# A change to a kernel

A Trainium2 kernel in Tile. Each change is traced through the code before it is run; then its result is given, and at the end why.

## The inputs

From the reference program:

~~~python
D_MODEL = 1024
BATCH = 1
SEQ = 256
DEPTH = 1
HEAD_DIM = 64
N_HEADS_NA = 8
N_HEADS_DIL = 8
D_NA = N_HEADS_NA * HEAD_DIM
D_DIL = N_HEADS_DIL * HEAD_DIM
D_MIX = D_NA + D_DIL
GRID_W = 64
NA_ROWS_MAX = 8
NA_COLS = 16
DIL_CONFIGS = ((128, 1), (512, 4), (2048, 16))
Q_BLOCK = 128
PEER_HEADS = 8
PEER_NKEYS = 128
PEER_N = PEER_NKEYS * PEER_NKEYS
PEER_DKEY = 256
PEER_TOPK = 16
PEER_TOKEN_BLOCK = 128
EPS = 1e-6
kernel_name = "hybrid_na_dilated_peer_block"
_drawn_inputs = setup_inputs
def setup_inputs(seed: int = 0) -> dict:
    key = jax.random.key(seed)
    ks = jax.random.split(key, 16)
    f32 = jnp.float32
    L, D = DEPTH, D_MODEL
    def nrm(k, shape, std):
        return jax.random.normal(k, shape, f32) * std
    return {
        "x": nrm(ks[0], (BATCH, SEQ, D), 1.0),
        "c": nrm(ks[1], (BATCH, D), 1.0),
        "ada_w": nrm(ks[2], (L, D, 6 * D), 0.5 * D ** -0.5),
        "ada_b": nrm(ks[3], (L, 6 * D), 0.01),
        "norm1_g": 1.0 + nrm(ks[4], (L, D), 0.02),
        "w_in": nrm(ks[5], (L, D, 3 * D_MIX), D ** -0.5),
        "na_rpb": nrm(ks[6], (L, N_HEADS_NA, 2 * NA_ROWS_MAX - 1, 2 * NA_COLS - 1), 0.1),
        "out_norm_na_g": 1.0 + nrm(ks[7], (L, D_NA), 0.02),
        "out_norm_dil_g": 1.0 + nrm(ks[8], (L, D_DIL), 0.02),
        "w_out": nrm(ks[9], (L, D_MIX, D), D_MIX ** -0.5),
        "norm2_g": 1.0 + nrm(ks[10], (L, D), 0.02),
        "peer_wq": nrm(ks[11], (L, D, PEER_HEADS * PEER_DKEY), D ** -0.5),
        "peer_subkeys": nrm(ks[12], (L, 2, PEER_NKEYS, PEER_DKEY // 2), (PEER_DKEY // 2) ** -0.5),
        "peer_u": nrm(ks[13], (L, PEER_N, D), D ** -0.5),
        "peer_v": nrm(ks[14], (L, PEER_N, D), 1.0),
        "final_g": 1.0 + nrm(ks[15], (D,), 0.02),
    }
def setup_inputs(seed=0):
    import zlib
    import numpy as np
    out = dict(_drawn_inputs(seed))
    spreads = {}
    factors = {'norm1_g': 4.169,
     'na_rpb': 2.865,
     'out_norm_na_g': 69.623,
     'out_norm_dil_g': 71.765,
     'final_g': 23.04,
     'norm2_g': 17.964}
    for name, (base, spread) in spreads.items():
        noise = np.random.default_rng([zlib.crc32(name.encode()), seed]).standard_normal(out[name].shape)
        drawn = base * np.exp(spread * noise) if base else spread * noise
        out[name] = __import__('jax').numpy.asarray(drawn.astype(out[name].dtype))
    for name, factor in factors.items():
        out[name] = (out[name] * factor).astype(out[name].dtype)
    return out
~~~

## The kernel

This version passes the check below.

~~~python
import numpy as np
from contextlib import ExitStack
import concourse.bass as bass
import concourse.tile as tile
from concourse import mybir
F32 = mybir.dt.float32
F32R = mybir.dt.float32r
I32 = mybir.dt.int32
U32 = mybir.dt.uint32
AF = mybir.ActivationFunctionType
OP = mybir.AluOpType
AX = mybir.AxisListType
D = 1024
S = 256
HD = 64
NH = 8
NKEY = 128
TOPK = 16
NEXP = NKEY * NKEY
EPS = 1e-6
BIG = 1e30
LOW = -3e38
AHEAD = 28
BESIDE = 38
LEAD = 1
LATE = 2
E2AT = 0
GATE2 = 90
ENDLEAD = 2
LAST = 3
GIB = 8
WI = 'bbbbbbbbbbbb'
LEADS = (0, 1, 2, 2, 2, 2, 2, 2)
WARM = (3, 1)
QC = 4
WO = "bbbbbbbb"
KX = 8
CP = (4, 4, 4, 4, 4, 4, 9, 9)
NPAIR = 2
PRE = 2
KW = "cbcbcbcc"
KV = "bccc"
HEADS = ((), (), (0,), (1,), (2,), (3,), (4, 5), (6, 7), (8, 9), (10, 11), (12, 13), (14, 15), (), (), (), ())
ADA = (1, 1, 0, 1, 1, 1, 1, 1, 1, 1, 1, 1, 1, 0, 0, 0)
NP = 4
NB = [TOPK // (a + 1) for a in range(TOPK)]
START = [sum(NB[:a]) for a in range(TOPK)]
NCAND = sum(NB)
C_C, C_ADAB, C_N1, C_N2, C_ON = 0, 8, 56, 64, 72
NCOLS = 80
def body(tc, xT, cols, ada, w_in, e2, w_out, wq, sk, u, v, fg, const, dil, out, dump=None):
    nc = tc.nc
    with ExitStack() as top:
        P0 = top.enter_context(tc.tile_pool(name="p0", bufs=1))
        UN = top.enter_context(tc.tile_pool(name="units", bufs=4))
        DR = top.enter_context(tc.tile_pool(name="dr", bufs=1, space=bass.MemoryType.DRAM))
        PM = top.enter_context(tc.tile_pool(name="pm", bufs=2, space=bass.MemoryType.PSUM))
        def dmp(name, ap):
            if dump is not None and name in dump:
                nc.gpsimd.dma_start(dump[name], ap)
        def load(src):
            t = UN.tile([128, 1024], F32, tag="raw", name="raw")
            nc.sync.dma_start(t, src)
            return t
        def split(raw, eng):
            hi = UN.tile([128, 1024], F32R, tag="hi", name="hi")
            nc.scalar.activation(hi, raw, AF.Copy)
            lo = UN.tile([128, 1024], F32R, tag="lo", name="lo")
            eng.tensor_tensor(lo, raw, hi.bitcast(F32), op=OP.subtract)
            return hi, lo
        order = []
        for i in range(4):
            order += [(w_in[0, 2 * i + j], KW[2 * i + j]) for j in range(2)]
            order.insert(len(order) - (i == 3), (w_in[0, 8 + i], KV[i]))
        rest = [w_in[1, 4 * w + i] for i in range(2) for w in range(2)]
        rest += [w_in[1, 8 + i] for i in range(4)]
        rest += [w_in[1, 4 * w + i] for i in range(2, 4) for w in range(2)]
        order += list(zip(rest, WI))
        order += [(w_out[g, i], WO[4 * g + i]) for g in range(2) for i in range(4)]
        order += [(wq[i], "c" if i < QC else "b") for i in range(16)]
        order += [(u[i], "b") for i in range(AHEAD + BESIDE)]
        order += [(v[i], "c") for i in range(AHEAD + BESIDE - 1)]
        for i in range(AHEAD + BESIDE - 1, NKEY - LAST):
            order += [(u[i + 1], "c"), (v[i], "c")]
        order += [(u[i], "c") for i in range(NKEY - LAST + 1, NKEY)]
        order += [(v[i], "c") for i in range(NKEY - LAST, NKEY)]
        ready = []
        taken = [0, 0]
        lead = [0]
        def unit():
            while len(ready) <= min(taken[0] + lead[0], len(order) - 1):
                src, kind = order[len(ready)]
                taken[1] += kind == "a"
                eng = nc.gpsimd if kind == "b" or kind == "a" and taken[1] % 2 else nc.vector
                ready.append(split(load(src), eng))
            taken[0] += 1
            return ready[taken[0] - 1]
        def mm3(ps, wh, wl, ah, al, first, last):
            nc.tensor.matmul(ps, wh, ah, start=first, stop=False)
            nc.tensor.matmul(ps, wh, al, start=False, stop=False)
            return nc.tensor.matmul(ps, wl, ah, start=False, stop=last)
        def mmT(ps, hl, act):
            h = hl[0].rearrange("p (k c) -> p k c", k=8)
            l = hl[1].rearrange("p (k c) -> p k c", k=8)
            for k in range(8):
                ins = mm3(ps, h[:, k, :], l[:, k, :], act[0][:, k, :], act[1][:, k, :], k == 0, k == 7)
            return ins
        col = P0.tile([128, NCOLS], F32)
        nc.sync.dma_start(col, cols)
        cst = P0.tile([128, 320], F32)
        ident, iota, mask = cst[:, 0:128], cst[:, 128:256], cst[:, 256:320]
        ones = P0.tile([128, 128], F32)
        nc.vector.memset(ones, 1.0)
        eps = P0.tile([128, 1], F32)
        nc.vector.memset(eps, EPS)
        half = P0.tile([128, 2], F32)
        nc.vector.memset(half, -0.5)
        mod = P0.tile([128, 6, 8], F32)
        def act_tiles(name):
            return tuple(P0.tile([128, 8, S], F32R, tag="h" + x, name=name + x) for x in "hl")
        x1d = DR.tile([2, 128, D], F32)
        g2d = DR.tile([8, 128], F32)
        sild = DR.tile([1, D], F32)
        iT = P0.tile([128, S], F32)
        jT = P0.tile([128, S], F32)
        gT = P0.tile([128, S], F32)
        def rstd(m, pool):
            r = pool.tile([128, 2], F32, name="rs", bufs=2)
            rstd.ins = nc.gpsimd.tensor_tensor(r, m, half, op=OP.pow).ins
            return r
        pre2 = top.enter_context(ExitStack())
        with ExitStack() as pre:
            PP = pre.enter_context(tc.tile_pool(name="pp", bufs=2, space=bass.MemoryType.PSUM))
            A = ExitStack()
            PA = A.enter_context(tc.tile_pool(name="pa", bufs=1))
            x_s = PA.tile([128, 8, S], F32)
            sq = PA.tile([128, 8, S], F32, tag="xd", name="sq1")
            zero = PA.tile([128, 512], F32, tag="xt", name="zero", bufs=2)
            nc.gpsimd.memset(zero, 0.0)
            nc.sync.dma_start(cst, const)
            sil = PA.tile([128, 8], F32)
            nc.scalar.activation(sil, col[:, C_C:C_C + 8], AF.Exp, scale=-1.0)
            nc.vector.tensor_scalar(sil, sil, 1.0, None, op0=OP.add)
            nc.vector.reciprocal(sil, sil)
            nc.vector.tensor_mul(sil, sil, col[:, C_C:C_C + 8])
            dg8 = PA.tile([128, 8, 128], F32, tag="e2s", name="dg8")
            nc.vector.tensor_tensor(dg8, ident[:, None, :].to_broadcast([128, 8, 128]), sil[:, :, None].to_broadcast([128, 8, 128]),
                                    op=OP.mult)
            silb = PA.tile([128, D], F32)
            for i in range(2):
                ps = PP.tile([128, 512], F32, tag="acc", name="silp")
                nc.tensor.matmul(ps, ones, dg8[:, 4 * i:4 * i + 4, :].rearrange("p k c -> p (k c)"), start=True, stop=True)
                nc.scalar.activation(silb[:, i * 512:(i + 1) * 512], ps, AF.Copy)
            nc.gpsimd.dma_start(sild, silb[0:1, :])
            gain0 = {s: PA.tile([128, 8], F32, name=f"gain0{s}") for s in (1, 4)}
            gain = {s: PA.tile([128, 8], F32, name=f"gain{s}") for s in (1, 4)}
            for s in gain0:
                nc.vector.tensor_scalar(gain0[s], col[:, C_ADAB + 8 * s:C_ADAB + 8 * s + 8], 1.0, None, op0=OP.add)
            def block_sum(s, k, raw):
                m = mod[:, s, k:k + 1]
                init = 0.0 if s in gain else col[:, C_ADAB + 8 * s + k:C_ADAB + 8 * s + k + 1]
                nc.vector.tensor_tensor_reduce(raw, raw, silb, 1.0, init, OP.mult, OP.add, m)
                if s in gain:
                    c = (C_N1 if s == 1 else C_N2) + k
                    nc.vector.tensor_scalar(gain[s][:, k:k + 1], m, gain0[s][:, k:k + 1], col[:, c:c + 1], op0=OP.add, op1=OP.mult)
            def load_pair(b, step, tag, n):
                raw = PA.tile([128, 2, D], F32, tag=tag, name="araw", bufs=n)
                nc.sync.dma_start(raw, bass.AP(tensor=ada.tensor, offset=ada.offset + b * 128 * D,
                                               ap=[[D, 128], [step * 128 * D, 2], [1, D]]))
                return raw
            raws = {}
            def load_first(k):
                raws[k] = load_pair(k, 8, *(("pair", NPAIR), ("pair", NPAIR), ("oTh", 1), ("oTl", 1), ("e2s", 1))[k % 5])
            def ada_unit(s, k):
                raw = load_pair(8 * s + 2 * k, 1, "pair", NPAIR)
                for i in range(2):
                    block_sum(s, 2 * k + i, raw[:, i, :])
            def warm(n):
                for i in range(n):
                    ps = PP.tile([128, 512], F32, tag="PT", name="warm")
                    nc.tensor.matmul(ps, ones, silb[:, 0:512], start=True, stop=True)
            def x1_square(b):
                t = PA.tile([128, S], F32, tag="p", name="xsq", bufs=NP)
                nc.scalar.activation(t, x_s[:, b, :], AF.Square)
                if b == 0:
                    x1_square.sum = t
                elif b < 7:
                    nc.vector.tensor_add(x1_square.sum, x1_square.sum, t)
                return t
            def x1_copy(b0):
                for T in range(2):
                    tp = PP.tile([128, 512], F32, tag="PT", name="xp")
                    for b in range(4):
                        nc.tensor.transpose(tp[:, b * 128:(b + 1) * 128], x_s[:, b0 + b, T * 128:(T + 1) * 128], ident)
                    xt = PA.tile([128, 512], F32, tag="xt", name="xt", bufs=2)
                    nc.scalar.activation(xt, tp, AF.Copy)
                    nc.scalar.dma_start(x1d[T, :, b0 * 128:(b0 + 4) * 128], xt)
            def spread(r, pool, tag):
                dg = PA.tile([128, 2, 128], F32, tag="dg", name="dg")
                ps = pool.tile([128, 512], F32, tag=tag, name="rps")
                nc.vector.tensor_tensor(dg, ident[:, None, :].to_broadcast([128, 2, 128]), r[:, :, None].to_broadcast([128, 2, 128]),
                                        op=OP.mult)
                nc.tensor.matmul(ps[:, :S], ones, dg.rearrange("p t c -> p (t c)"), start=True, stop=True)
                return ps[:, :S]
            def mean_sq(ssq, n):
                m = PA.tile([128, 2], F32, name="ms", bufs=2)
                for T in range(2):
                    nc.scalar.activation(m[:, T:T + 1], ssq[T], AF.Identity, scale=1.0 / n, bias=eps)
                return m
            def normed(rb, k, eng):
                eng.tensor_mul(xr[:, k, :], x_s[:, k, :], rb)
            def modulate(g, sh, dst, k, dve, eng):
                gk, b = g[:, k:k + 1], mod[:, sh, k:k + 1]
                t = PA.tile([128, S], F32, tag="t8", name="t8", bufs=4)
                hi = dst[0][:, k, :]
                nc.scalar.activation(hi, xr[:, k, :], AF.Identity, scale=gk, bias=b)
                if dve:
                    nc.vector.tensor_scalar(t, xr[:, k, :], gk, b, op0=OP.mult, op1=OP.add)
                else:
                    nc.scalar.activation(t, xr[:, k, :], AF.Identity, scale=gk, bias=b)
                eng.tensor_tensor(dst[1][:, k, :], t, hi.bitcast(F32), op=OP.subtract)
            xv = xT.rearrange("p (k t) -> p k t", k=8)
            for i in range(2):
                nc.sync.dma_start(x_s[:, 4 * i:4 * i + 4, :], xv[:, 4 * i:4 * i + 4, :])
            for k in range(PRE):
                load_first(k)
            qkp = [(PM if i < 2 else PP).tile([128, 512], F32, tag="mm" if i < 2 else "PT", name="qkp") for i in range(4)]
            for t in qkp:
                nc.tensor.matmul(t, ones, zero, start=True, stop=False)
            for i in range(2):
                nc.scalar.activation(sq[:, 4 * i:4 * i + 4, :], x_s[:, 4 * i:4 * i + 4, :], AF.Square)
                nc.vector.tensor_add(sq[:, 4 * i:4 * i + 2, :], sq[:, 4 * i:4 * i + 2, :], sq[:, 4 * i + 2:4 * i + 4, :])
            nc.vector.tensor_add(sq[:, 0:2, :], sq[:, 0:2, :], sq[:, 4:6, :])
            ssq = PP.tile([128, 256], F32, tag="S", name="ssq")
            for T in range(2):
                for i in range(2):
                    nc.tensor.matmul(ssq[:, T:T + 1], sq[:, i, T * 128:(T + 1) * 128], ones[:, 0:1], start=i == 0, stop=i == 1)
            rb = PA.tile([128, S], F32)
            nc.scalar.activation(rb, spread(rstd(mean_sq([ssq[:, T:T + 1] for T in range(2)], D), PA), PP, "acc"), AF.Copy)
            xr = PA.tile([128, 8, S], F32, tag="xd", name="xr1")
            h1 = act_tiles("h1")
            q_s = [PA.tile([128, 4, S], F32, name=f"q{g}") for g in range(2)]
            k_s = [PA.tile([128, 4, S], F32, name=f"k{g}") for g in range(2)]
            v_s = [PA.tile([128, 2, 512], F32, name=f"v{g}") for g in range(2)]
            ada_left = [(s, k) for s in (2, 3, 4) for k in range(4)]
            def more_ada():
                if ada_left:
                    ada_unit(*ada_left.pop(0))
            def qk_out(g, which, b, ps):
                if which == 0:
                    nc.scalar.activation(q_s[g][:, b, :], ps, AF.Copy, scale=-HD ** -0.5)
                elif g == 0:
                    nc.vector.tensor_copy(k_s[g][:, b, :], ps)
                else:
                    nc.scalar.activation(k_s[g][:, b, :], ps, AF.Copy)
            def qk_unit(g, which, b):
                hl = unit()
                ps = PM.tile([128, 512], F32, tag="mm", name="ps")
                mmT(ps[:, :S], hl, h1)
                qk_out(g, which, b, ps[:, :S])
            def qk_slice(k, hl):
                for c in range(8):
                    if c == CP[k]:
                        next_block(k + 2)
                    cs = slice(c * 128, (c + 1) * 128)
                    ps = qkp[c // 2][:, c % 2 * S:(c % 2 + 1) * S]
                    for w, a in ((0, 0), (0, 1), (1, 0)):
                        nc.tensor.matmul(ps, hl[w][:, cs], h1[a][:, k, :], start=False, stop=k == 7 and c % 2 == 1 and w == 1)
            vps = {}
            def v_unit(g, b):
                hl = unit()
                if b == 0:
                    vps[g] = [(PM if g else PP).tile([128, 512], F32, tag="mm" if g else "acc", name="vps") for _ in range(2)]
                for kk in range(2):
                    for T in range(2):
                        a = [h1[x][:, 2 * b + kk, T * 128:(T + 1) * 128] for x in range(2)]
                        w = [hl[x][:, kk * 512:(kk + 1) * 512] for x in range(2)]
                        mm3(vps[g][T], a[0], a[1], w[0], w[1], b == 0 and kk == 0, b == 3 and kk == 1)
                if b == 3:
                    nc.scalar.activation(v_s[g][:, 0, :], vps[g][0], AF.Copy)
                    nc.vector.tensor_copy(v_s[g][:, 1, :], vps[g][1])
            osb = {}
            probs = {}
            def att_scores(g, h):
                o = (h % 2) * 64
                ri = PA.tile([128, 2], F32, tag="ri", name="ri", bufs=4)
                ps = []
                for T in range(2):
                    sp = PP.tile([128, 256], F32, tag="S", name="sp")
                    nc.tensor.matmul(sp, q_s[g][o:o + 64, h // 2, T * 128:(T + 1) * 128], k_s[g][o:o + 64, h // 2, :],
                                     start=True, stop=True)
                    if g == 0:
                        bias = e2s[:, h, 2 - 2 * T:6 - 2 * T, :].rearrange("p s k -> p (s k)")
                    else:
                        bias = dls[:, h, 128 - 128 * T:384 - 128 * T]
                    st = PA.tile([128, 256], F32, tag="st", name="st", bufs=3)
                    mn = PA.tile([128, 1], F32, tag="mn", name="mn", bufs=4)
                    nc.vector.tensor_tensor_reduce(st, sp, bias, 1.0, 3e38, OP.add, OP.min, mn)
                    p = PA.tile([128, 256], F32, tag="p", name="p", bufs=NP)
                    nc.scalar.activation(p, st, AF.Exp, scale=-1.0, bias=mn, accum_out=ri[:, T:T + 1])
                    ps.append(p)
                probs[g, h] = ps, ri
            def att_turn(g, h):
                ps, ri = probs[g, h]
                pT = PP.tile([128, 2, 2, 128], F32, tag="PT", name="pTp")
                for T in range(2):
                    for b in range(2):
                        nc.tensor.transpose(pT[:, b, T, :], ps[T][:, b * 128:(b + 1) * 128], ident)
                pts = PA.tile([128, 2, 2, 128], F32, tag="pts", name="pts", bufs=2)
                nc.scalar.activation(pts, pT, AF.Copy)
                nc.vector.reciprocal(ri, ri)
                probs[g, h] = pts, ri
            def att_values(g, h):
                pts, ri = probs.pop((g, h))
                if h == 0:
                    osb[g] = PA.tile([128, 2, 512], F32, name=f"os{g}")
                op = PP.tile([128, 2, HD], F32, tag="acc", name="op")
                for T in range(2):
                    for b in range(2):
                        nc.tensor.matmul(op[:, T, :], pts[:, b, T, :], v_s[g][:, b, h * HD:(h + 1) * HD],
                                         start=b == 0, stop=b == 1)
                nc.vector.tensor_tensor(osb[g][:, :, h * HD:(h + 1) * HD], op, ri[:, :, None].to_broadcast([128, 2, HD]),
                                        op=OP.mult)
            oT = (PA.tile([128, 8, S], F32R, tag="oTh", name="oTh"), PA.tile([128, 8, S], F32R, tag="oTl", name="oTl"))
            def att_block(g, b):
                tp = PP.tile([128, 512], F32, tag="PT", name="tp")
                for T in range(2):
                    nc.tensor.transpose(tp[:, T * 128:(T + 1) * 128], osb[g][:, T, b * 128:(b + 1) * 128], ident)
                gn = col[:, C_ON + 4 * g + b:C_ON + 4 * g + b + 1]
                hi = oT[0][:, 4 * g + b, :]
                nc.scalar.activation(hi, tp[:, :S], AF.Copy, scale=gn)
                nc.vector.scalar_tensor_tensor(oT[1][:, 4 * g + b, :], tp[:, :S], gn, hi.bitcast(F32),
                                               op0=OP.mult, op1=OP.subtract)
            rbs = {}
            def att_norm(g):
                sq = PA.tile([128, 2], F32, tag="osq", name="osq")
                scr = PA.tile([128, 512], F32, tag="scr", name="scr")
                for T in range(2):
                    nc.scalar.activation(scr, osb[g][:, T, :], AF.Square, accum_out=sq[:, T:T + 1])
                rbs[g] = PA.tile([128, S], F32, name=f"rb{g}")
                ps = spread(rstd(mean_sq([sq[:, T:T + 1] for T in range(2)], 512), PA), PP, "acc")
                nc.scalar.activation(rbs[g], ps, AF.Copy)
            def wo_unit(g, c2):
                hl = unit()
                hv = [t.rearrange("p (k c) -> p k c", k=4) for t in hl]
                for cc in range(2):
                    ps = PM.tile([128, 512], F32, tag="mm", name="ps")
                    for k in range(4):
                        mm3(ps[:, :S], hv[0][:, k, cc * 128:(cc + 1) * 128], hv[1][:, k, cc * 128:(cc + 1) * 128],
                            oT[0][:, 4 * g + k, :], oT[1][:, 4 * g + k, :], k == 0, k == 3)
                    b = 2 * c2 + cc
                    t = PA.tile([128, S], F32, tag="t8", name="yt", bufs=4)
                    nc.vector.tensor_mul(t, ps[:, :S], rbs[g])
                    nc.vector.scalar_tensor_tensor(x_s[:, b, :], t, mod[:, 2, b:b + 1], x_s[:, b, :],
                                                   op0=OP.mult, op1=OP.add)
            def next_block(k):
                for s in range(2):
                    block_sum(s, k, raws[k][:, s, :])
                normed(rb, k, nc.gpsimd if k < KX else nc.vector)
                modulate(gain[1], 0, h1, k, False, nc.gpsimd)
            next_block(0)
            next_block(1)
            for k in range(8):
                lead[0] = LEADS[k]
                hl = unit() if k < 7 else None
                if k + PRE < 8:
                    load_first(k + PRE)
                if k == 7:
                    v_unit(0, 3)
                    hl = unit()
                qk_slice(k, hl)
                if k % 2 and k < 7:
                    v_unit(0, k // 2)
            e2s = PA.tile([128, NH, 6, 64], F32, tag="e2s", name="e2s")
            e3 = e2s.rearrange("p h s k -> p (h s) k")
            lead[0] = LEAD
            for c in range(8):
                qk_out(0, c // 4, c % 4, qkp[c // 2][:, c % 2 * S:(c % 2 + 1) * S])
            dmp("h1", h1[0].bitcast(F32))
            steps = [lambda i=i, w=w: qk_unit(1, w, i) for i in range(2) for w in range(2)]
            steps += [lambda i=i: v_unit(1, i) for i in range(4)]
            steps += [lambda i=i, w=w: qk_unit(1, w, i) for i in range(2, 4) for w in range(2)]
            steps += [lambda i=i: wo_unit(0, i) for i in range(4)]
            queue = [h for hs in HEADS for h in hs]
            at = {h: i for i, hs in enumerate(HEADS) for h in hs}
            for i in range(len(steps)):
                if i == E2AT:
                    nc.sync.dma_start(e2s, e2.rearrange("p (h s k) -> p h s k", h=NH, s=6))
                steps[i]()
                for n in range(ADA[i]):
                    more_ada()
                if i == 1:
                    nc.vector.tensor_tensor(e3, mask[:, None, :].to_broadcast([128, NH * 6, 64]), e3, op=OP.subtract)
                for d, stage in ((0, att_scores), (1, att_turn), (2, att_values), (3, att_block)):
                    for h in queue:
                        if at[h] + d == i and (d < 3 or h % 2):
                            stage(h // 8, h % 8 if d < 3 else h % 8 // 2)
                            if d == 2 and h % 8 == 7:
                                att_norm(h // 8)
                            if d == 0 and h == 7:
                                dls = PA.tile([128, NH, 384], F32, tag="xd", name="dls")
                                nc.sync.dma_start(dls, dil.rearrange("p (h s) -> p h s", h=NH))
            att_block(1, 3)
            while ada_left:
                more_ada()
            dmp("oT", oT[0].bitcast(F32))
            for i in range(4):
                wo_unit(1, i)
                for b in (2 * i, 2 * i + 1):
                    last = x1_square(b)
                if i == 1:
                    x1_copy(0)
            ssq = [PP.tile([128, 512], F32, tag="acc", name="ssq2") for _ in range(2)]
            for n, t in enumerate((x1_square.sum, last)):
                for T in range(2):
                    nc.tensor.matmul(ssq[T][:, 0:1], t[:, T * 128:(T + 1) * 128], ones[:, 0:1], start=n == 0, stop=n == 1)
            m = mean_sq([ssq[T][:, 0:1] for T in range(2)], D)
            x1_copy(4)
            warm(WARM[0])
            dmp("x1T", x_s)
            rb = spread(rstd(m, PA), PP, "S")
            warm(WARM[1])
            h2 = act_tiles("h2")
            xr = PA.tile([128, 8, S], F32, tag="xd", name="xr2")
            for k in range(8):
                normed(rb, k, nc.vector)
                modulate(gain[4], 3, h2, k, True, nc.gpsimd if k % 2 else nc.vector)
            dmp("h2", h2[0].bitcast(F32))
            A.close()
            GAP = top.enter_context(tc.tile_pool(name="gap", bufs=1))
            GA = GAP.tile([128, AHEAD, S], F32)
            WK = top.enter_context(tc.tile_pool(name="wk", bufs=2))
            mm_ins = {}
            def u_chunk(i):
                hl = unit()
                ps = PM.tile([128, 512], F32, tag="mm", name="ps")
                mm_ins[i] = mmT(ps[:, :S], hl, h2).ins
                return ps
            B = ExitStack()
            PB = B.enter_context(tc.tile_pool(name="pb", bufs=1))
            sks = PB.tile([128, 2, NKEY], F32)
            nc.sync.dma_start(sks, sk.rearrange("p (a n) -> p a n", a=2))
            tv = PB.tile([128, 2, 2, NH, TOPK], F32)
            ti = PB.tile([128, 2, 2, NH, TOPK], U32)
            tf = PB.tile([128, 2, 2, NH, TOPK], F32)
            def top16(vals, idx, src, scr):
                nc.vector.max(vals[:, 0:8], src)
                nc.vector.max_index(idx[:, 0:8], vals[:, 0:8], src)
                nc.vector.match_replace(scr, vals[:, 0:8], src, LOW)
                nc.vector.max(vals[:, 8:16], scr)
                nc.vector.max_index(idx[:, 8:16], vals[:, 8:16], scr)
            scores = {}
            qts = {}
            def q_unit(h, p):
                hl = unit()
                ps = PM.tile([128, 512], F32, tag="mm", name="ps")
                mmT(ps[:, :S], hl, h2)
                qts[h, p] = PB.tile([128, S], F32, tag="qt", name="qt", bufs=3)
                nc.scalar.activation(qts[h, p], ps[:, :S], AF.Copy)
            def score(h, p):
                qt = qts.pop((h, p))
                sp = PP.tile([128, 2, NKEY], F32, tag="S", name="scp")
                for T in range(2):
                    nc.tensor.matmul(sp[:, T, :], qt[:, T * 128:(T + 1) * 128], sks[:, p, :], start=True, stop=True)
                ss = PB.tile([128, 2, NKEY], F32, tag="ss", name="ss", bufs=16)
                nc.scalar.activation(ss, sp, AF.Copy)
                scores[h, p] = ss
            def best_keys(h):
                for p in range(2):
                    for T in range(2):
                        s2 = PB.tile([128, NKEY], F32, tag="s2", name="s2", bufs=2)
                        top16(tv[:, T, p, h, :], ti[:, T, p, h, :], scores[h, p][:, T, :], s2)
            cv = PB.tile([128, 2, NH, NCAND], F32)
            ci = PB.tile([128, 2, NH, NCAND], F32)
            bv = PB.tile([128, 2, NH, TOPK], F32)
            bi = PB.tile([128, 2, NH, TOPK], U32)
            bf = PB.tile([128, 2, NH, TOPK], F32)
            idf = PB.tile([128, 2, NH, TOPK], F32)
            def pairs(dst, t, T, hs, n):
                for a0, a1 in ((0, 1), (1, 2), (2, 3), (3, 4), (4, 5), (5, 8), (8, 16)):
                    nb = NB[a0]
                    w = a1 - a0
                    s0 = START[a0]
                    o = dst[:, T, hs, s0:s0 + w * nb].rearrange("p h (a b) -> p h a b", a=w)
                    nc.vector.tensor_tensor(o, t[:, T, 0, hs, a0:a1, None].to_broadcast([128, n, w, nb]),
                                            t[:, T, 1, hs, None, 0:nb].to_broadcast([128, n, w, nb]), op=OP.add)
            def candidates(h0, n):
                hs = slice(h0, h0 + n)
                for T in range(2):
                    nc.vector.tensor_scalar(tf[:, T, 0, hs, :], ti[:, T, 0, hs, :], float(NKEY), None, op0=OP.mult)
                    nc.vector.tensor_copy(tf[:, T, 1, hs, :], ti[:, T, 1, hs, :])
                    pairs(cv, tv, T, hs, n)
                    pairs(ci, tf, T, hs, n)
                    for h in range(h0, h0 + n):
                        s2 = PB.tile([128, NCAND], F32, tag="c2", name="c2", bufs=2)
                        top16(bv[:, T, h, :], bi[:, T, h, :], cv[:, T, h, :], s2)
                    nc.vector.tensor_copy(bf[:, T, hs, :], bi[:, T, hs, :])
                    for h in range(h0, h0 + n):
                        eq = PB.tile([128, TOPK, NCAND], F32, tag="eq", name="eq", bufs=2)
                        nc.vector.tensor_tensor(eq, bf[:, T, h, :, None].to_broadcast([128, TOPK, NCAND]),
                                                iota[:, None, 0:NCAND].to_broadcast([128, TOPK, NCAND]), op=OP.is_equal)
                        nc.vector.tensor_tensor(eq, eq, ci[:, T, h, None, :].to_broadcast([128, TOPK, NCAND]), op=OP.mult)
                        nc.vector.tensor_reduce(idf[:, T, h, :], eq, axis=AX.X, op=OP.add)
            def finish_routing(after):
                gt = PB.tile([128, 2, NH, TOPK], F32)
                gs = PB.tile([128, 2, NH], F32)
                nc.vector.tensor_tensor(gt, bv, bv[:, :, :, 0:1].to_broadcast([128, 2, NH, TOPK]), op=OP.subtract)
                with tc.issue_after(after):
                    nc.scalar.activation(gt, gt, AF.Exp)
                nc.vector.tensor_reduce(gs, gt, axis=AX.X, op=OP.add)
                nc.vector.reciprocal(gs, gs)
                nc.vector.tensor_tensor(gt, gt, gs[:, :, :, None].to_broadcast([128, 2, NH, TOPK]), op=OP.mult)
                idi = PB.tile([128, 2, 128], I32)
                nc.vector.tensor_copy(idi, idf.rearrange("p t h k -> p t (h k)"))
                ii = PB.tile([128, 2, 2, 128], I32)
                nc.vector.tensor_scalar(ii[:, 0], idi, 7, None, op0=OP.logical_shift_right)
                nc.vector.tensor_scalar(ii[:, 1], idi, 127, None, op0=OP.bitwise_and)
                fi = PB.tile([128, 2, 2, 128], F32)
                nc.vector.tensor_copy(fi, ii)
                for src, dst in ((fi[:, 0], iT), (fi[:, 1], jT), (gt.rearrange("p t h k -> p t (h k)"), gT)):
                    tp = PP.tile([128, 2, 128], F32, tag="PT", name="rtp")
                    for T in range(2):
                        with tc.issue_after(mm_ins[AHEAD - LATE - 1]):
                            nc.tensor.transpose(tp[:, T, :], src[:, T, :], ident)
                    nc.vector.tensor_copy(dst, tp.rearrange("p a b -> p (a b)"))
            def look_ahead(i):
                ps = u_chunk(i)
                return nc.scalar.activation(GA[:, i, :], ps[:, :S], AF.Gelu)
            for h in range(NH):
                for p in range(2):
                    with tc.issue_after(rstd.ins):
                        q_unit(h, p)
                    if h or p:
                        score(*divmod(2 * h + p - 1, 2))
            score(NH - 1, 1)
            for h in range(NH):
                best_keys(h)
                if h % 2:
                    candidates(h - 1, 2)
            for i in range(AHEAD - LATE):
                ins = look_ahead(i)
            finish_routing(ins.ins)
            for i in range(AHEAD - LATE, AHEAD):
                look_ahead(i)
            dmp("iT", iT)
            dmp("jT", jT)
            dmp("gT", gT)
            B.close()
        GBP = top.enter_context(tc.tile_pool(name="gbp", bufs=1))
        GB = GBP.tile([128, NKEY - AHEAD, S], F32)
        def cell(i, t0, t1):
            return GA[:, i, t0:t1] if i < AHEAD else GB[:, i - AHEAD, t0:t1]
        done = AHEAD
        PG = pre2.enter_context(tc.tile_pool(name="pg", bufs=2, space=bass.MemoryType.PSUM))
        for n in range(S // 4):
            t0 = 4 * n
            gp = PG.tile([128, 4, NKEY], F32, tag="g", name="gp")
            jm = WK.tile([128, 4, 128], F32, tag="wx", name="jm", bufs=4)
            nc.vector.tensor_tensor(jm, iota[:, None, :].to_broadcast([128, 4, 128]),
                                    jT[:, t0:t0 + 4, None].to_broadcast([128, 4, 128]), op=OP.is_equal)
            gi = WK.tile([128, 4, 128], F32, tag="wx", name="gi", bufs=4)
            for t in range(t0, t0 + 4):
                nc.vector.tensor_scalar(gi[:, t - t0, :], iota, iT[:, t:t + 1], gT[:, t:t + 1], op0=OP.is_equal, op1=OP.mult)
                nc.tensor.matmul(gp[:, t - t0, :], jm[:, t - t0, :], gi[:, t - t0, :], start=True, stop=True)
            gv = gp.rearrange("p t i -> p i t")
            ga = GA[:, :, t0:t0 + 4]
            nc.vector.tensor_tensor(ga, gv[:, 0:AHEAD, :], ga, op=OP.mult)
            m = done - AHEAD
            if m:
                gb = GB[:, 0:m, t0:t0 + 4]
                nc.vector.tensor_tensor(gb, gv[:, AHEAD:done, :], gb, op=OP.mult)
            nc.scalar.activation(GB[:, m:, t0:t0 + 4], gv[:, done:, :], AF.Copy)
            while (done - AHEAD) * (S // 4) < (n + 1) * BESIDE:
                te = t0 + 4
                ps = u_chunk(done)
                w = WK.tile([128, S], F32, tag="w", name="w")
                nc.scalar.activation(w[:, :te], ps[:, :te], AF.Gelu)
                nc.vector.tensor_mul(cell(done, 0, te), w[:, :te], cell(done, 0, te))
                if te < S:
                    nc.scalar.activation(cell(done, te, S), ps[:, te:S], AF.Gelu)
                done += 1
        with tc.tile_pool(name="py", bufs=1, space=bass.MemoryType.PSUM) as PY:
            yp = [[PY.tile([128, 512], F32, name=f"y{T}{f}") for f in range(2)] for T in range(2)]
            W = {}
            def gated(i):
                if i < done:
                    w = cell(i, 0, S)
                else:
                    ps = u_chunk(i)
                    w = WK.tile([128, S], F32, tag="w", name="w")
                    nc.scalar.activation(w, ps[:, :S], AF.Gelu)
                    nc.vector.tensor_mul(w, w, cell(i, 0, S))
                wx = WK.tile([128, 2, S], F32R, tag="wx", name="wx", bufs=4)
                wh, wl = wx[:, 0, :], wx[:, 1, :]
                nc.scalar.activation(wh, w, AF.Copy)
                nc.vector.tensor_sub(wl, w, wh.bitcast(F32))
                W[i] = (wh, wl)
            def give(i, hl, T, f):
                ts, fs = slice(T * 128, (T + 1) * 128), slice(f * 512, (f + 1) * 512)
                wh, wl = W[i]
                mm3(yp[T][f], wh[:, ts], wl[:, ts], hl[0][:, fs], hl[1][:, fs], i == 0, i == NKEY - 1)
            def row(t):
                return load(bass.AP(tensor=t.tensor, offset=t.offset, ap=[[0, 128], [1, D]]))
            def gate2(k):
                if k == 0:
                    gate2.sil = row(sild)
                if k:
                    c = C_ADAB + 40 + k - 1
                    nc.vector.tensor_tensor_reduce(gate2.raw, gate2.raw, gate2.sil, 1.0, col[:, c:c + 1], OP.mult, OP.add,
                                                   mod[:, 5, k - 1:k])
                if k < 8:
                    gate2.raw = load(ada[(40 + k) * 128:(41 + k) * 128, :])
                else:
                    gp = PG.tile([128, 512], F32, tag="g", name="gp2")
                    nc.tensor.transpose(gp[0:8, 0:128], mod[:, 5, :], ident)
                    g2r = WK.tile([8, 128], F32, tag="w", name="g2r")
                    nc.scalar.activation(g2r, gp[0:8, 0:128], AF.Copy)
                    nc.gpsimd.dma_start(g2d, g2r)
            gated(0)
            for i in range(NKEY - LAST):
                gated(i + 1)
                if GATE2 <= i <= GATE2 + 8:
                    gate2(i - GATE2)
                hl = unit()
                for T in range(2):
                    for f in range(2):
                        give(i, hl, T, f)
            lead[0] = ENDLEAD
            for i in range(NKEY - LAST + 1, NKEY):
                gated(i)
            hls = [unit() for i in range(LAST)]
            for T in range(2):
                for f in range(2):
                    for i in range(LAST):
                        give(NKEY - LAST + i, hls[i], T, f)
            g2b, fgb = row(g2d), row(fg)
            ssq = WK.tile([128, 2, 2], F32, name="fssq")
            m = WK.tile([128, 2], F32, name="fms")
            r = WK.tile([128, 2], F32, name="frs")
            x1 = [load(x1d[T]) for T in range(2)]
            ys = [UN.tile([128, D], F32, tag="hi", name="yo") for T in range(2)]
            def scale_out(T, f):
                fs = slice(f * 512, (f + 1) * 512)
                if f == 0:
                    nc.scalar.activation(ys[T][:, fs], ys[T][:, fs], AF.Copy, scale=r[:, T:T + 1])
                else:
                    (nc.vector if T else nc.gpsimd).tensor_scalar(ys[T][:, fs], ys[T][:, fs], r[:, T:T + 1], None, op0=OP.mult)
                nc.sync.dma_start(out[T * 128:(T + 1) * 128, fs], ys[T][:, fs])
            for T in range(2):
                y = ys[T]
                scr = UN.tile([128, D], F32, tag="lo", name="scr")
                for f in range(2):
                    fs = slice(f * 512, (f + 1) * 512)
                    nc.vector.tensor_tensor(y[:, fs], yp[T][f], g2b[:, fs], op=OP.mult)
                    nc.vector.tensor_add(y[:, fs], y[:, fs], x1[T][:, fs])
                    nc.scalar.activation(scr[:, fs], y[:, fs], AF.Square, scale=D ** -0.5, accum_out=ssq[:, T, f:f + 1])
                nc.vector.tensor_scalar(m[:, T:T + 1], ssq[:, T, 0:1], ssq[:, T, 1:2], EPS, op0=OP.add, op1=OP.add)
                nc.gpsimd.tensor_tensor(r[:, T:T + 1], m[:, T:T + 1], half[:, 0:1], op=OP.pow)
                for f in range(2):
                    fs = slice(f * 512, (f + 1) * 512)
                    (nc.vector if T else nc.gpsimd).tensor_mul(y[:, fs], y[:, fs], fgb[:, fs])
                if T == 0:
                    scale_out(0, 1)
            scale_out(0, 0)
            for f in (1, 0):
                scale_out(1, f)
def constants():
    c = np.arange(128)
    const = np.zeros((128, 320), np.float32)
    const[:, 0:128] = np.eye(128)
    const[:, 128:256] = np.arange(128)
    c0 = np.clip(c % 64 - 8, 0, 64 - 16)[:, None]
    kc = np.arange(64)[None, :]
    const[:, 256:320] = np.where((kc >= c0) & (kc < c0 + 16), 0.0, BIG)
    d = np.abs(np.arange(384)[None, :] - 128 - c[:, None])
    m = (d <= 64).astype(np.float64) + (d % 4 == 0) + (d % 16 == 0)
    lm = np.log(np.maximum(m, 1.0))
    dil = np.empty((128, NH, 384), np.float32)
    for h in range(NH):
        dil[:, h, :] = np.where(m > 0, 2.0 ** -(h + 1) * d - lm, BIG)
    return const, dil.reshape(128, NH * 384)
def _t_units(w, n):
    return np.ascontiguousarray(w.reshape(8, 128, n, 128).transpose(2, 1, 0, 3)).reshape(n, 128, 1024)
def layout(x, c, ada_w, ada_b, norm1_g, w_in, na_rpb, out_norm_na_g, out_norm_dil_g,
           w_out, norm2_g, peer_wq, peer_subkeys, peer_u, peer_v, final_g):
    A = np.ascontiguousarray
    x, c, ada_w, ada_b, norm1_g, w_in, na_rpb, out_norm_na_g, out_norm_dil_g, w_out, norm2_g, peer_wq, peer_subkeys, \
        peer_u, peer_v, final_g = (np.asarray(a) for a in (
            x, c, ada_w, ada_b, norm1_g, w_in, na_rpb, out_norm_na_g, out_norm_dil_g, w_out, norm2_g, peer_wq,
            peer_subkeys, peer_u, peer_v, final_g))
    a = {}
    a["xT"] = A(x[0].T.reshape(8, 128, S).transpose(1, 0, 2)).reshape(128, 8 * S)
    cl = [c[0], ada_b[0], norm1_g[0], norm2_g[0], out_norm_na_g[0], out_norm_dil_g[0]]
    a["cols"] = A(np.concatenate([z.reshape(-1, 128).T for z in cl], axis=1))
    a["ada"] = A(ada_w[0].T)
    wi = []
    for g in range(2):
        b = g * 1536
        vw = w_in[0][:, b + 1024:b + 1536].reshape(4, 2, 128, 512).transpose(0, 2, 1, 3).reshape(4, 128, 1024)
        qk = w_in[0][:, b:b + 1024]
        wi.append(np.concatenate([_t_units(qk, 8) if g else qk.reshape(8, 128, 1024), vw], axis=0))
    a["w_in"] = A(np.stack(wi))
    rp = np.zeros((NH, 7, 127), np.float32)
    rp[:, :, 48:79] = na_rpb[0][:, 4:11, :]
    e2 = np.empty((2, 64, NH, 6, 64), np.float32)
    for r2 in range(2):
        for cc in range(64):
            e2[r2, cc] = rp[:, 1 - r2:7 - r2, 63 - cc:127 - cc]
    a["e2"] = e2.reshape(128, NH * 6 * 64)
    a["w_out"] = A(w_out[0].reshape(2, 4, 128, 4, 256).transpose(0, 3, 2, 1, 4)).reshape(2, 4, 128, 1024)
    a["wq"] = _t_units(peer_wq[0], 16)
    a["sk"] = A(peer_subkeys[0].transpose(2, 0, 1)).reshape(128, 2 * NKEY)
    a["u"] = A(peer_u[0].reshape(NKEY, 128, 8, 128).transpose(0, 3, 2, 1)).reshape(NKEY, 128, 1024)
    a["v"] = A(peer_v[0].reshape(NKEY, 128, 1024))
    a["fg"] = A(final_g[None, :])
    a["const"], a["dil"] = constants()
    return a
def kernel(**inputs):
    import concourse.bacc as bacc
    from concourse.bass_utils import run_bass_kernel_spmd
    nc = bacc.Bacc("TRN2", target_bir_lowering=False, num_devices=1)
    arrays, args = {}, {}
    for name, a in layout(**inputs).items():
        arrays["in_" + name] = a
        args[name] = nc.dram_tensor("in_" + name, a.shape, mybir.dt.from_np(a.dtype), kind="ExternalInput").ap()
    args["out"] = nc.dram_tensor("out_0", (S, D), F32, kind="ExternalOutput").ap()
    with tile.TileContext(nc) as tc:
        body(tc, **args)
    r = run_bass_kernel_spmd(nc, [arrays], core_ids=[0])
    return np.asarray(r.results[0]["out_0"]).reshape(1, S, D)
~~~

## The check

Each version is built for the chip and then run in the instruction-level simulator with its race detector on. The run must end, and the outputs must be finite and agree with the reference within bounds. A version can fail by a data race, a semaphore race, a deadlock, NaN or inf, wrong values, a read of memory that it has not written, or a refusal by the build. The simulator fills memory that was never written with NaN and refuses most reads of bytes that still belong to an earlier tile. Tile gives a tile its slot at its first write; tiles of one tag take their slots in the order in which the code first writes them, while other ready work may be reordered; a deadlock over slots is found when the kernel is built.

## Change 1, to the kernel above

~~~diff
--- before.py
+++ after.py
@@ -29,19 +29,20 @@
 ENDLEAD = 2
 LAST = 3
 GIB = 8
-WI = 'bbbbbbbbbbbb'
+WI = 'bbbbbbbb'
 LEADS = (0, 1, 2, 2, 2, 2, 2, 2)
 WARM = (3, 1)
 QC = 4
 WO = "bbbbbbbb"
-KX = 8
+KX = 'bbcc'
+MASK = 0
 CP = (4, 4, 4, 4, 4, 4, 9, 9)
 NPAIR = 2
 PRE = 2
 KW = "cbcbcbcc"
 KV = "bccc"
-HEADS = ((), (), (0,), (1,), (2,), (3,), (4, 5), (6, 7), (8, 9), (10, 11), (12, 13), (14, 15), (), (), (), ())
-ADA = (1, 1, 0, 1, 1, 1, 1, 1, 1, 1, 1, 1, 1, 0, 0, 0)
+HEADS = ((), (0, 1), (2, 3), (4, 5), (6, 7), (8, 9), (10, 11), (12, 13), (14, 15), (), (), ())
+ADA = (1, 1, 1, 1, 1, 1, 1, 1, 1, 1, 1, 1)
 NP = 4
 NB = [TOPK // (a + 1) for a in range(TOPK)]
 START = [sum(NB[:a]) for a in range(TOPK)]
@@ -71,10 +72,10 @@
         order = []
         for i in range(4):
             order += [(w_in[0, 2 * i + j], KW[2 * i + j]) for j in range(2)]
-            order.insert(len(order) - (i == 3), (w_in[0, 8 + i], KV[i]))
-        rest = [w_in[1, 4 * w + i] for i in range(2) for w in range(2)]
-        rest += [w_in[1, 8 + i] for i in range(4)]
-        rest += [w_in[1, 4 * w + i] for i in range(2, 4) for w in range(2)]
+            extra = [(w_in[0, 8 + i], KV[i]), (w_in[1, i], KX[i])]
+            at = len(order) - (i == 3)
+            order[at:at] = extra
+        rest = [w_in[1, 8 + i] for i in range(4)] + [w_in[1, 4 + 2 * i + w] for i in range(2) for w in range(2)]
         order += list(zip(rest, WI))
         order += [(w_out[g, i], WO[4 * g + i]) for g in range(2) for i in range(4)]
         order += [(wq[i], "c" if i < QC else "b") for i in range(16)]
@@ -224,9 +225,11 @@
                 nc.sync.dma_start(x_s[:, 4 * i:4 * i + 4, :], xv[:, 4 * i:4 * i + 4, :])
             for k in range(PRE):
                 load_first(k)
-            qkp = [(PM if i < 2 else PP).tile([128, 512], F32, tag="mm" if i < 2 else "PT", name="qkp") for i in range(4)]
-            for t in qkp:
+            def bank(pool, tag):
+                t = pool.tile([128, 512], F32, tag=tag, name="qkp")
                 nc.tensor.matmul(t, ones, zero, start=True, stop=False)
+                return t
+            qkp = [bank(PM, "mm"), bank(PM, "mm"), bank(PP, "PT"), bank(PP, "PT")]
             for i in range(2):
                 nc.scalar.activation(sq[:, 4 * i:4 * i + 4, :], x_s[:, 4 * i:4 * i + 4, :], AF.Square)
                 nc.vector.tensor_add(sq[:, 4 * i:4 * i + 2, :], sq[:, 4 * i:4 * i + 2, :], sq[:, 4 * i + 2:4 * i + 4, :])
@@ -258,14 +261,25 @@
                 ps = PM.tile([128, 512], F32, tag="mm", name="ps")
                 mmT(ps[:, :S], hl, h1)
                 qk_out(g, which, b, ps[:, :S])
+            def slices(k, ps, w):
+                for c in range(w[0].shape[1] // 128):
+                    o = ps[c // 2][:, c % 2 * S:(c % 2 + 1) * S]
+                    for x, a in ((0, 0), (0, 1), (1, 0)):
+                        nc.tensor.matmul(o, w[x][:, c * 128:(c + 1) * 128], h1[a][:, k, :], start=False,
+                                         stop=k == 7 and c % 2 == 1 and x == 1)
+                    yield
+            def x_unit(i):
+                hl = unit()
+                if i == 0:
+                    xp.extend([bank(PP, "S"), bank(PP, "S")])
+                for kk in range(2):
+                    for _ in slices(2 * i + kk, xp, [t[:, kk * 512:(kk + 1) * 512] for t in hl]):
+                        pass
+            xp = []
             def qk_slice(k, hl):
-                for c in range(8):
+                for c, _ in enumerate(slices(k, qkp, hl)):
                     if c == CP[k]:
                         next_block(k + 2)
-                    cs = slice(c * 128, (c + 1) * 128)
-                    ps = qkp[c // 2][:, c % 2 * S:(c % 2 + 1) * S]
-                    for w, a in ((0, 0), (0, 1), (1, 0)):
-                        nc.tensor.matmul(ps, hl[w][:, cs], h1[a][:, k, :], start=False, stop=k == 7 and c % 2 == 1 and w == 1)
             vps = {}
             def v_unit(g, b):
                 hl = unit()
@@ -356,7 +370,7 @@
             def next_block(k):
                 for s in range(2):
                     block_sum(s, k, raws[k][:, s, :])
-                normed(rb, k, nc.gpsimd if k < KX else nc.vector)
+                normed(rb, k, nc.gpsimd)
                 modulate(gain[1], 0, h1, k, False, nc.gpsimd)
             next_block(0)
             next_block(1)
@@ -367,18 +381,21 @@
                     load_first(k + PRE)
                 if k == 7:
                     v_unit(0, 3)
+                    x_unit(3)
                     hl = unit()
                 qk_slice(k, hl)
                 if k % 2 and k < 7:
                     v_unit(0, k // 2)
+                    x_unit(k // 2)
             e2s = PA.tile([128, NH, 6, 64], F32, tag="e2s", name="e2s")
             e3 = e2s.rearrange("p h s k -> p (h s) k")
             lead[0] = LEAD
             for c in range(8):
                 qk_out(0, c // 4, c % 4, qkp[c // 2][:, c % 2 * S:(c % 2 + 1) * S])
+            for c in range(4):
+                qk_out(1, c // 2, c % 2, xp[c // 2][:, c % 2 * S:(c % 2 + 1) * S])
             dmp("h1", h1[0].bitcast(F32))
-            steps = [lambda i=i, w=w: qk_unit(1, w, i) for i in range(2) for w in range(2)]
-            steps += [lambda i=i: v_unit(1, i) for i in range(4)]
+            steps = [lambda i=i: v_unit(1, i) for i in range(4)]
             steps += [lambda i=i, w=w: qk_unit(1, w, i) for i in range(2, 4) for w in range(2)]
             steps += [lambda i=i: wo_unit(0, i) for i in range(4)]
             queue = [h for hs in HEADS for h in hs]
@@ -389,7 +406,7 @@
                 steps[i]()
                 for n in range(ADA[i]):
                     more_ada()
-                if i == 1:
+                if i == MASK:
                     nc.vector.tensor_tensor(e3, mask[:, None, :].to_broadcast([128, NH * 6, 64]), e3, op=OP.subtract)
                 for d, stage in ((0, att_scores), (1, att_turn), (2, att_values), (3, att_block)):
                     for h in queue:
@@ -698,7 +715,10 @@
         b = g * 1536
         vw = w_in[0][:, b + 1024:b + 1536].reshape(4, 2, 128, 512).transpose(0, 2, 1, 3).reshape(4, 128, 1024)
         qk = w_in[0][:, b:b + 1024]
-        wi.append(np.concatenate([_t_units(qk, 8) if g else qk.reshape(8, 128, 1024), vw], axis=0))
+        if g:
+            xw = np.concatenate([qk[:, 0:256], qk[:, 512:768]], axis=1).reshape(4, 2, 128, 512).transpose(0, 2, 1, 3).reshape(4, 128, 1024)
+            qk = np.concatenate([xw, _t_units(qk, 8)[[2, 6, 3, 7]]], axis=0)
+        wi.append(np.concatenate([qk.reshape(8, 128, 1024), vw], axis=0))
     a["w_in"] = A(np.stack(wi))
     rp = np.zeros((NH, 7, 127), np.float32)
     rp[:, :, 48:79] = na_rpb[0][:, 4:11, :]
~~~

### Trace

1. The hunks in order.
 - Constants: `WI` falls to 8 letters, `KX` becomes `'bbcc'`, `MASK = 0`, and `HEADS` and `ADA` shrink to 12 entries.
 - `order`: each of four trips inserts a v unit of group 0 and `w_in[1, i]`; `rest` becomes units 8..11, then 4..7.
 - `bank()` allocates and zeroes one PSUM tile; it serves `qkp` (tags `mm`, `PT`).
 - `slices`, `x_unit`, `xp`: two new [128, 512] accumulators on tag `S`; `qk_slice` is rebuilt on the generator.
 - `next_block` always uses gpsimd for `normed`.
 - The k loop calls `x_unit`; four `qk_out(1, ...)` calls follow; four `qk_unit` steps go.
 - `e3` is masked at `i == MASK`.
 - `layout`: group 1 of `w_in` gets a new unit order.

2. Does the unit stream match its takers? Trips 0..2 give w0 w1 v0 x0, w2 w3 v1 x1, w4 w5 v2 x2. Trip 3 has `at = len(order) - 1`, giving w6 v3 x3 w7. Takers: k=0 w0; k=1 w1, then `v_unit(0, 0)` v0 and `x_unit(0)` x0; k=3 and k=5 alike; k=6 takes w6; k=7 skips the first `unit()`, then takes v3, x3 and w7. All agree. `rest` has 8 entries and `WI` 8 letters, so `zip` drops none. The total for both groups is 16 + 8 = 24, as before at 12 + 12. `w_out` and the later units keep their places.

3. Does the host data match? `xw` joins columns 0:256 (q blocks 0, 1) and 512:768 (k blocks 0, 1) into [1024, 512]. The reshape to (4, 2, 128, 512) and transpose put row 256i + 128kk + p at unit i, partition p, half kk. `x_unit` reads `t[:, kk * 512:(kk + 1) * 512]` with block `2 * i + kk`, which is that row block. Within it c=0,1 are q and c=2,3 are k; `qk_out(1, c // 2, c % 2, ...)` reads bank `c // 2`, half `c % 2`, where `slices` wrote them. Units 4..7 are `_t_units(qk, 8)[[2, 6, 3, 7]]` = q2, k2, q3, k3; the steps run (w=0, i=2), (1, 2), (0, 3), (1, 3). Equal. Both parts are (4, 128, 1024), so concatenation and reshape hold.

4. Generator. `w[0].shape[1] // 128` is 8 for a whole unit and 4 for a half. For c=3 of the half, `ps[1]` exists. The three products are (hi, h1 hi), (hi, h1 lo), (lo, h1 hi), the same set as before. `stop` falls on k=7, odd c, x=1, the last matmul into each bank. In `qk_slice`, `next_block(k + 2)` now comes after the matmuls of c=4 instead of before them. Is block k+2 still in time? k=0 makes block 2, k=5 makes block 7, each before slice k+2; `load_first(k + PRE)` is called before `qk_slice`. CP of 9 for k=6,7 never matches, and no block 8 exists.

5. Do the `x_unit` calls find their activations? `x_unit(0)` after slice 1 reads h1 blocks 0 and 1; `x_unit(1)` after slice 3 reads 2 and 3; `x_unit(3)` at k=7 reads 6 and 7, made during slices 4 and 5. Closed.

6. PSUM. Tags: mm 2, acc 2, PT 2, S 2 = 8 banks. An `S` tile of 512 fp32 is 2048 bytes, one bank, and each PSUM tile is already padded to a bank. `ssq` is the first `S` tile; the second new bank needs its slot, and `ssq` is last read by `mean_sq`, which precedes h1 itself. The next `S` tiles are `sp` in `att_scores` at step 1, after `qk_out(1, ...)` has drained `xp`. No `S` tile is wanted in between, so there is no cycle.

7. Accumulation flags. `bank` issues `start=True` over all 512 columns with `zero`, so both halves have their bits set, and every later matmul has `start=False`. The Trainium skill's PSUM page says a `first_mm` clears the whole bank across the written quadrants; no second start enters an `xp` bank while it is open, so neither half loses its sum. `qkp` sits in other banks.

8. Is `zero` still intact at `x_unit(0)`? It is on tag `xt` with two slots, and the only other writer is `xt` in `x1_copy`, reached in the late `wo_unit(1, 1)` trip. The longer read holds the slot properly.

9. Step schedule. There are 4 + 4 + 4 = 12 steps, and `HEADS` and `ADA` have 12 entries. `vps[1]` takes both `mm` banks at step 0; `qkp[0]` and `qkp[1]` were drained by the loop of eight. The copies after step 3 free them before `qk_unit` at step 4.
 Heads 0,1 run scores at step 1; heads 6,7 at step 4, so values and `att_norm(0)` fall at step 6 and `att_block(0, 3)` at step 7. `wo_unit(0, 0)` is step 8. In time.
 Heads 8,9 at step 5 and 10,11 at step 6 use blocks 0 and 1, from `xp`. Heads 12,13 at step 7 use block 2, made at steps 4 and 5. Heads 14,15 at step 8 use block 3, made at steps 6 and 7. `v_s[1]` exists from step 3, and values of head 8 come at step 7.
 Heads 14,15: turn 9, values and `att_norm(1)` 10, block 11, the last index. The explicit `att_block(1, 3)` afterwards writes the same values again and is ordered as an ordinary rewrite.

10. `dls` and the mask. `dls` is loaded at step 4, after the scores of head 7, before step 5 reads it; its `xd` slot was last `xr1`, whose readers ended with block 7. The `e2s` slot was held by `raws[4]`, read in `next_block(4)`. Its DMA is written before `steps[0]()`, the mask after, and scores start at step 1. Closed.

11. Ada. `ada_left` has 12 pairs and one is taken per step. The four with s=2 are done after step 3, before `wo_unit` reads `mod[:, 2]` at step 8; s=3 and s=4 finish by step 11.

12. Could the doubled heads jam the slots? Two heads write four `p` tiles, `NP` is 4, and the next pair's scores are written in code before the turn of this pair. The new `p` waits for transposes written later. Those transposes need only `PT` banks, and the `pts` copies need values of earlier heads, which need `acc` and `v_s`. Neither needs the newer `p`, so the ready work can proceed. With `ri` (4), the third pair waits for values of the first pair, which likewise do not need the third. The chain has no edge back. With one head per step fewer were in flight, but the chain is acyclic at two, and mm is not on it. `PT` starts free, since `qkp[2]` and `qkp[3]` are drained.

13. Units pool. Four slots with a lead of 2: at k=7, taking index 15 emits up to index 17, whose slot belonged to index 13 (v3), already used in code. Kinds `b` and `c` only choose the engine of an SBUF subtraction, legal on both. `normed` on gpsimd reads SBUF `rb`, not PSUM; the later PSUM `rb` uses `nc.vector`. SBUF gains no tile.

14. Weighing. The riskiest new access is the accumulation into the two `S` banks beside the attention's use of that tag; it closes with `qk_out(1, c // 2, c % 2, xp[c // 2]...)` ahead of step 1. The next risk, the unit permutation, matches on both sides. No fault was found, so the forecast is that the version passes.

Verdict before the run: it passes the check (chance of passing: 91 in 100).

### Result

The version passed the check.

## Why change 1 passed

A near version read memory that it had not written, or went out of bounds:

~~~text
RuntimeError: Attempt to read data for sbuf tensor oTh_158 (id: 40) accessed memory that's potentially conflicting with
  - araw_496 (line 168, 
~~~

From that version to this one:

~~~diff
--- before.py
+++ after.py
@@ -42,5 +42,5 @@
 KW = "cbcbcbcc"
 KV = "bccc"
-HEADS = ((), (0,), (1, 2), (3, 4), (5, 6), (7, 8), (9, 10), (11, 12), (13, 14), (15,), (), ())
+HEADS = ((), (0, 1), (2, 3), (4, 5), (6, 7), (8, 9), (10, 11), (12, 13), (14, 15), (), (), ())
 ADA = (1, 1, 1, 1, 1, 1, 1, 1, 1, 1, 1, 1)
 NP = 4
~~~

Group 0's output projection starts at step 8: four `v_unit` and four `qk_unit` steps precede `wo_unit(0, 0)`, where the parent had twelve steps before it. `wo_unit` reads all four blocks `oT[0][:, 4 * g + k, :]`, and `steps[i]()` is called before the attention stages of the same `i`. So `att_block(0, 3)` must be issued by step 7, and head 7's scores by step 4. Here `HEADS` puts `(6, 7)` at step 4: turn 5, values and `att_norm(0)` 6, block 7.

The near version puts head 7 in `(7, 8)` at step 5. Its values fall at step 7 and its block at step 8, after `wo_unit(0, 0)` has been issued in that trip. Block 3 of `oT` is then read before any write. Tag `oTh` earlier held `araw` tiles from `load_first` (k = 2 and 7), which fits the message: a read of `oTh_158` conflicting with `araw_496`.

The deciding rule is the code's call order: a read issued before its write gets no dependency on that write. The message shows the checker refusing stale bytes. In the parent kernel, head 7 at step 7 gave block 3 at step 10, against `wo_unit(0, 0)` at step 12. Chip behaviour was not run.

The trace in hindsight. The forecast was right. Step 9 decided it: "`att_norm(0)` fall at step 6 and `att_block(0, 3)` at step 7. `wo_unit(0, 0)` is step 8." Recounted, that is a margin of one step, exactly what the near version lost. Step 14 ranked the `S` banks and the unit permutation as the main risks and left this margin out. The result settles, at the build, the slot cycle doubted in step 12 and, for the simulator, the data order of steps 2 and 3 and the shared `S` banks of steps 6 and 7. Step 12 reasoned about slot waits without timing, but each edge it used is printed.

To carry over. When a software-pipelined schedule is shortened, add each stage's offset to the new position of its last producer and compare it with the first consumer's step, counting whether the consumer is called before or after the stages within one trip.
